# A change to a kernel

A Trainium2 kernel in raw Bass. Each change is traced through the code before it is run; then its result is given, and at the end why.

## The inputs

From the reference program:

~~~python
D_MODEL = 1024
BATCH = 1
SEQ = 256
DEPTH = 2
MIX_WIDTH = 2 * D_MODEL
RET_WIDTH = MIX_WIDTH // 4
SSD_WIDTH = MIX_WIDTH // 2
FOX_WIDTH = MIX_WIDTH // 4
RET_HEAD_DIM = 128
RET_HEADS = RET_WIDTH // RET_HEAD_DIM
SSD_HEAD_DIM = 64
SSD_HEADS = SSD_WIDTH // SSD_HEAD_DIM
SSD_GROUPS = 2
SSD_STATE = 128
CONV_K = 4
CONV_DIM = SSD_WIDTH + 2 * SSD_GROUPS * SSD_STATE
FOX_HEAD_DIM = 64
FOX_HEADS = FOX_WIDTH // FOX_HEAD_DIM
CHUNK = 128
Q_BLOCK = 128
ROPE_BASE = 10000.0
EPS = 1e-6
IN_SIZES = (RET_WIDTH, RET_WIDTH, RET_WIDTH, RET_WIDTH,
            CONV_DIM, SSD_HEADS, SSD_WIDTH,
            FOX_WIDTH, FOX_WIDTH, FOX_WIDTH, FOX_WIDTH,
            FOX_HEADS)
N_IN = sum(IN_SIZES)
IN_OFFSETS = tuple(int(v) for v in np.cumsum(IN_SIZES)[:-1])
GRID_W = 64
CTX_LEN = 256
CONV_DIM_2 = 512
CONV_K_2 = 31
MLSTM_HEADS = 4
MLSTM_DIM = 1024
MLSTM_HEAD_DIM = MLSTM_DIM // MLSTM_HEADS
MLSTM_CHUNK = 64
M_INIT = -1e30
ATTN_HEADS = 8
ATTN_KV_HEADS = 2
def setup_inputs(seed=0):
    out = dict(first_inputs(seed))
    for name, value in second_inputs(seed + 1).items():
        if name != "x":
            out[name + "_2"] = value
    return out
def setup_inputs(seed=0):
    import zlib
    import numpy as np
    out = dict(_drawn_inputs(seed))
    spreads = {}
    factors = {'norm_g': 5.324,
     'conv_b': 6.723,
     'd_skip': 9.439,
     'ssd_norm_g': 8.0,
     'b_forget': 3.666,
     'norm1_w_2': 7.552,
     'norm2_w_2': 6.51,
     'branch_gate_b_2': 8.0,
     'conv_dw_b_2': 8.0,
     'conv_ln_w_2': 8.0,
     'conv_ln_b_2': 8.0,
     'mlstm_norm_w_2': 8.0,
     'q_norm_w_2': 8.0,
     'k_norm_w_2': 8.0,
     'ffn_conv_b_2': 7.051}
    for name, (base, spread) in spreads.items():
        noise = np.random.default_rng([zlib.crc32(name.encode()), seed]).standard_normal(out[name].shape)
        drawn = base * np.exp(spread * noise) if base else spread * noise
        out[name] = jnp.asarray(drawn.astype(out[name].dtype))
    for name, factor in factors.items():
        out[name] = (out[name] * factor).astype(out[name].dtype)
    return out
~~~

## The kernel

This version passes the check below. Parts that the changes do not touch are left out, as marked.

~~~python
from contextlib import ExitStack
import numpy as np
import concourse.bass as bass
from concourse import mybir
F32 = mybir.dt.float32
F32R = mybir.dt.float32r
I32 = mybir.dt.int32
ALU = mybir.AluOpType
ACT = mybir.ActivationFunctionType
AX_X = mybir.AxisListType.X
P = 128
D = 1024
KT = D // P
SEQ = 256
CTX = 256
# ... lines 16 to 34 left out
TT = CTX + SEQ
# ... lines 36 to 188 left out
def main_slots(w):
# ... lines 190 to 209 left out
    for l in range(DEPTH):
# ... lines 211 to 221 left out
        for b, (name, nk) in enumerate((("w_conv_out_2", 4), ("w_attn_out_2", 4), ("w_mlstm_out_2", 8))):
            gate = (0, 2, 1)[b]
            for s in range(4):
                gates.append(whole(("bg", l, b, s), w["w_in_2"], l, BG + gate * D + s * 256))
# ... lines 226 to 234 left out
        for s in range(4):
            for part, nk in enumerate((8, 8, 6)):
                yield whole(("down", l, s, part), w["ffn_w_down_2"], l, s * 256, part * D, nk)
# ... lines 238 to 261 left out
    def step(self, *names):
        self.n += 1
        for name in names:
            self.found[name] = (self.key, self.n)
        return self.sems[self.key], 1
    def wait_ge(self, sem, value):
        if self.seen.get(id(sem), 0) < value:
            self.eng.wait_ge(sem, value)
            self.seen[id(sem)] = value
def program(nc, w, out, known):
# ... lines 272 to 274 left out
    with ctx:
# ... lines 276 to 278 left out
        ps = ctx.enter_context(nc.psum_tensor("ps", [P, 8, 512], F32))
# ... lines 280 to 355 left out
        A = Carve()
# ... lines 357 to 380 left out
        rms1 = A(SEQ)
# ... lines 382 to 397 left out
        fqT, fkT = xcT[:, 0:4, 0:CTX], xcT[:, 4:8, 0:CTX]
        xT = xcT[:, :, CTX:TT]
# ... lines 400 to 484 left out
        def when(name):
            if known is None:
                return sems["pe"], 0
            key, value = known[name]
            return sems[key], value
        @block.sync
        def _(sync):
# ... lines 492 to 521 left out
            for n in range(2 * ADA_FIRST + 1, len(slots)):
                if slots[n][0] == ("akv", 0, 0):
                    sp.wait_ge(*when(("full", ("foxs", DEPTH - 1, FOX_HEADS - 1))))
                    load("ctx_in", xcT[:, :, 0:CTX], w["ctx_t"], "ctx_in")
# ... lines 526 to 531 left out
        def _(tensor):
# ... lines 533 to 536 left out
            def unit(name, banks=None):
                banks = banks or rotation[0]
                b = banks[turn_of.get(banks, 0) % len(banks)]
                turn_of[banks] = turn_of.get(banks, 0) + 1
                if bank_owner[b] is not None:
                    pe.wait_ge(*when(("read", bank_owner[b])))
                bank_owner[b] = name
                units[name] = b
                return ps[:, b, :]
# ... lines 546 to 607 left out
            def group_spread(u, r, n):
                w = n // 4
                for g in range(4):
                    i = mm(u[:, g * w:(g + 1) * w], ident[:, g * 32:g * 32 + 1].to_broadcast([P, P]), r)
                return i
            def first_layer(l):
# ... lines 614 to 638 left out
                def project_tok(part, n):
                    for s in range(n):
                        wt = take((part, l, s))
                        if (part, s) == ("rv", 0):
                            u = unit(("nb1", l))
                            pe.wait_ge(*when(("rms1", l)))
                            group_spread(u, rms1[:, 0:SEQ // 4], SEQ).then_inc(*pe.step(("full", ("nb1", l))))
# ... lines 646 to 760 left out
                    tensor.transpose(u[:, SEQ:CAUSAL], s[:, SEQ:CAUSAL], ident).then_inc(*pe.step(("full", ("foxt", l, h))))
                def fox_values(h):
                    if h % 2 == 0:
                        unit(("foxo", l, h // 2), FOXO_BANKS)
                    u = ps[(h % 2) * 64:(h % 2 + 1) * 64, units[("foxo", l, h // 2)], 0:SEQ]
                    pe.wait_ge(*when(("fv", l, h // 4)))
                    pe.wait_ge(*when(("foxpT", l, h)))
                    mm(u, fv[:, 0, h * 64:(h + 1) * 64], fox_pT[:, h % 2, 0:SEQ], True, False)
                    mm(u[:, P:SEQ], fv[:, 1, h * 64:(h + 1) * 64], fox_pT[:, h % 2, SEQ:CAUSAL], False, True).then_inc(*pe.step(("foxv", l, h), ("full", ("foxo", l, h // 2))))
                def stats():
                    u = unit(("stats", l), FOXO_BANKS)
                    for h in range(RET_HEADS):
                        pe.wait_ge(*when(("retsq", l, h // 2)))
                        for b in range(2):
                            mm(u[:, 2 * h + b:2 * h + b + 1], k1[:, h, b * P:(b + 1) * P], one_col)
                    for b in range(2):
                        for t in range(KT):
                            pe.wait_ge(*when(("usq", l, t)))
                            i = mm(u[:, 8 + b:9 + b], xconv[:, t, b * P:(b + 1) * P], one_col, t == 0, t == KT - 1)
                    i.then_inc(*pe.step(("full", ("stats", l))))
                def spread(name, c0, n):
                    u = unit(name, FOX_BANKS)
                    pe.wait_ge(*when(("rstd_col", l)))
                    for c in range(n):
                        i = mm(u[:, c * P:(c + 1) * P], rstd_col[:, c0 + c:c0 + c + 1].to_broadcast([P, P]), ident)
                    i.then_inc(*pe.step(("full", name)))
                for t in range(KT):
                    ssd_step(t)
                def project_out(s, half, j):
                    name = ("wo", 1, l, s, half)
                    if j == 0:
                        take(name)
                        unit(("wo1", l, s, half), FOX_BANKS if half else WO_BANKS)
                    u = ps[:, units[("wo1", l, s, half)], j * SEQ:(j + 1) * SEQ]
                    i = split_strip(u, name, j, 0, mixed_low, half * KT, end=SEQ, high=[mixed_high(half * KT + k) for k in range(KT)])
                    i.then_inc(*pe.step(("used_half", half_no[name, j]), *([("full", ("wo1", l, s, half)), ("used", name)] if j else [])))
                for h in range(FOX_HEADS):
                    fox_turn(h)
                    if h + 2 < FOX_HEADS:
                        fox_scores(h + 2)
                    if h:
                        fox_values(h - 1)
                    project_out(h // 2, 0, h % 2)
                    if h == 0:
                        stats()
                    if h == 2:
                        spread(("ssdr", l), 8, 2)
                    if h in (5, 6):
                        spread(("retr", l, h - 5), 4 * (h - 5), 4)
                fox_values(FOX_HEADS - 1)
                for s in range(4):
                    for j in range(2):
                        project_out(s, 1, j)
            for l in range(DEPTH):
                first_layer(l)
            u = unit("ssqc")
            for t in range(KT):
                pe.wait_ge(*when(("sqc", t)))
                i = group_sum(u, ctx_sq[:, t, :], CTX, t)
            i.then_inc(*pe.step(("full", "ssqc")))
            u, ug = unit("ssqf"), unit("ssqg")
            for t in range(KT):
                pe.wait_ge(*when(("sqf", t)))
                i = group_sum(u, xconv[:, t, :], SEQ, t)
                pe.wait_ge(*when(("sqg", t)))
                ig = group_sum(ug, x_gained[:, t, :], SEQ, t)
            ig.then_inc(*pe.step(("full", "ssqf"), ("full", "ssqg")))
            def second_layer(l):
                lo = 0 if l < DEPTH - 1 else CTX
                width = TT - lo
                rotation[0] = tuple(range(8 if l else 7))
                def norm(i2, lo):
                    u = unit(("ssq2", l, i2))
                    for t in range(KT):
                        pe.wait_ge(*when(("sq2", l, i2, t)))
                        i = group_sum(u, hT[:, t, lo:TT], TT - lo, t)
# ... lines 837 to 848 stand in the diff
                    group_spread(u[:, lo:TT], rr[:, 0, 0:(TT - lo) // 4], TT - lo).then_inc(*pe.step(("full", ("nb", l, i2))))
                if l:
                    norm(0, 0)
                wt = take(("akv", l, 0))
                norm_spread(0, 0)
                u = unit(("ak", l))
                for k in range(KT):
                    pe.wait_ge(*when(("h2", l, 0, k)))
                    i = mm(u, wt[:, k, 0:P], hT[:, k, :], k == 0, k == KT - 1)
                i.then_inc(*pe.step(("full", ("ak", l))))
                u = unit(("av", l))
                for b in range(4):
                    for k in range(KT):
                        i = mm(u[:, b * P:(b + 1) * P], hT[:, k, b * P:(b + 1) * P], wt[:, k, P:2 * P], k == 0, k == KT - 1)
                i.then_inc(*pe.step(("full", ("av", l)), ("used", ("akv", l, 0))))
                def project_slot(part, s, lo, branch=()):
                    name = (part, l) + branch + (s,)
                    take(name)
                    for j in range(2):
                        strip_name = (part, l) + branch + (2 * s + j,)
                        u = unit(strip_name)
                        i = split_strip(u[:, lo:TT], name, j, lo)
                        i.then_inc(*pe.step(("full", strip_name), ("used", name), ("used_half", half_no[name, j])))
                        if j == 0:
                            ada_sums(name)
                def project(part, n, lo, begin=0):
                    for s in range(begin, n):
                        project_slot(part, s, lo)
                def project_values(n, banks=tuple(range(8))):
                    s, b2, b = n // 4, n // 2 % 2, n % 2
                    wt = take(("mv", l, s)) if n % 4 == 0 else slot_view(("mv", l, s))
                    u = ps[:, units[("mv", l, s, b2)], :] if b else unit(("mv", l, s, b2), banks)
                    at = (2 * b2 + b) * P
                    for k in range(KT):
                        pe.wait_ge(*when(("h_back", l, k)))
                        i = mm(u[:, b * 256:(b + 1) * 256], hT[:, k, at:at + P], wt[:, k, :], k == 0, k == KT - 1)
                    i.then_inc(*pe.step(("full", ("mv", l, s, b2)), ("used", ("mv", l, s))))
                for s in range(2):
                    for part in ("cug", "cua"):
                        project_slot(part, s, lo)
                take(("mg", l))
                u = unit(("mgraw", l))
                i = split_strip(u[0:16, :], ("mg", l), 0, 0)
                i.then_inc(*pe.step(("full", ("mgraw", l)), ("used", ("mg", l)), ("used_half", half_no[("mg", l), 0])))
                project("mk", 1, 0)
                for g in range(4):
                    u = unit(("mg", l, g))
                    pe.wait_ge(*when(("g_raw", l)))
                    mm(u[0:4, :], ident[0:16, g * 4:g * 4 + 4], g_raw).then_inc(*pe.step(("full", ("mg", l, g))))
                project("mk", 4, 0, 1)
                rotation[0] = tuple(range(8))
                project("aq", 2, lo)
                project("mq", 4, lo)
                u = unit(("mcol", l))
                pe.wait_ge(*when(("g_row", l, 0)))
                pe.wait_ge(*when(("g_row", l, 1)))
                for d in range(2):
                    for b in range(4):
                        at = (d * 4 + b) * 4
                        tensor.transpose(u[:, at:at + 4], g_c[:, d, b * P:(b + 1) * P], ident[0:4, 0:4])
                        i = tensor.transpose(u[:, 32 + at:36 + at], g_x[:, 2 * d + 1, b * P:(b + 1) * P], ident[0:4, 0:4])
                i.then_inc(*pe.step(("full", ("mcol", l))))
                u = unit(("kq", l))
                pe.wait_ge(*when(("aksq", l)))
                mm(u, const("blk"), sqt[:, 4, :]).then_inc(*pe.step(("full", ("kq", l))))
                for t in range(4):
                    u = unit(("qq", l, t))
                    pe.wait_ge(*when(("aqsq", l, t)))
                    mm(u[:, lo:TT], const("blk"), sqt[:, t, lo:TT]).then_inc(*pe.step(("full", ("qq", l, t))))
                for quarter in range(4):
                    project_values(quarter)
                u = unit(("rk2", l))
                pe.wait_ge(*when(("aknorm", l)))
                mm(u[:, 0:SEQ], const("rotb"), ak[:, CTX:TT]).then_inc(*pe.step(("full", ("rk2", l))))
                for i2 in range(2):
# ... lines 924 to 926 left out
                    mm(u, const("rotb"), aq[:, 2 * i2:2 * i2 + 2, CTX:TT]).then_inc(*pe.step(("full", ("rq2", l, i2))))
# ... lines 928 to 933 left out
                streams = [(CTX, TT)] if lo else [(0, CTX), (CTX, TT)]
# ... lines 935 to 987 left out
                def m_scores(hd):
                    for s in range(4):
                        a = lo if s < 2 else CTX
# ... lines 991 to 1120 left out
        def full(name):
            return ("full", name)
# ... lines 1123 to 1125 left out
        def _(scalar):
            a = Steps(scalar, "act", sems, found)
            def rms_root(unit_name, o, n, name, lo=0, hi=None):
                a.wait_ge(*when(full(unit_name)))
                scalar.activation(o, bank(unit_name)[:, lo:hi], ACT.Sqrt, scale=1.0 / n, bias=eps).then_inc(*a.step(name, read(unit_name)))
# ... lines 1131 to 1165 left out
            def first_layer(l):
# ... lines 1167 to 1173 left out
                rms_root(("ssq1", l), rms1[:, 0:SEQ // 4], D, ("root1", l), 0, SEQ // 4)
# ... lines 1175 to 1247 left out
                        scalar.activation(xs_tok[:, b, half * 512:(half + 1) * 512], bank(("xst", l, b, half)), ACT.Copy).then_inc(*a.step(("xst", l, b, half), read(("xst", l, b, half))))
                for i2 in range(2):
                    a.wait_ge(*when(("reto", l, i2)))
                    scalar.activation(k1[:, 2 * i2:2 * i2 + 2, :], q1[:, 2 * i2:2 * i2 + 2, :], ACT.Square).then_inc(*a.step(("retsq", l, i2)))
                def gate(part, s):
                    dst = {"z": zs, "rg": rgs, "fg": fgs}[part]
                    high_parts(one, half_no[(part, l, s), 1] + 2)
                    sums_out((part, l, s))
                    a.wait_ge(*when(full((part, l, s))))
                    scalar.activation(dst[:, 2 * s:2 * s + 2, :].rearrange("p a b -> p (a b)"), bank((part, l, s)), ACT.Silu).then_inc(*a.step((part, l, s), read((part, l, s))))
                def ssd_exp(h):
                    a.wait_ge(*when(("ssdd", l, h)))
                    scalar.activation(ssd_e[:, h % 4, :], ssd_e[:, h % 4, :], ACT.Exp).then_inc(*a.step(("ssde", l, h)))
                def u_done(t):
                    a.wait_ge(*when(("u", l, t)))
                    scalar.activation(xconv[:, t, :], mixed[:, t, :], ACT.Square).then_inc(*a.step(("usq", l, t)))
                    a.wait_ge(*when(("retv", l, RET_HEADS - 1)))
                    scalar.activation(mixed_high(t), mixed[:, t, :], ACT.Copy, scale=col(g1, "ssd_norm_g")[:, t:t + 1]).then_inc(*a.step(("h_high", "wo1", l, t)))
                ssd_exp(0)
                ssd_exp(1)
                for t in range(KT - 1):
                    ssd_exp(2 * t + 2)
                    raw_out(SSD_GATES[t][:1] + (l,) + SSD_GATES[t][1:])
                    ssd_exp(2 * t + 3)
                    gate(*SSD_GATES[t])
                    if t > 1:
                        u_done(t - 2)
                def fox_exps(h):
                    hb = h % 2
                    a.wait_ge(*when(("foxm", l, h)))
                    s = fox_s[:, hb, :]
                    scalar.activation(s[:, 0:P], s[:, 0:P], ACT.Exp, bias=fox_nm[:, hb, 0:1], accum_out=fox_sum[:, hb, 0:1]).then_inc(*a.step())
                    scalar.activation(s[:, P:CAUSAL], s[:, P:CAUSAL], ACT.Exp, bias=fox_nm[:, hb, 1:2], accum_out=fox_sum[:, hb, 1:2]).then_inc(*a.step(("foxe", l, h)))
                u_done(5)
                fox_exps(0)
                gate(*SSD_GATES[7])
                u_done(6)
                u_done(7)
                mixing = ("wo1", l)
                def mixed_highs(*tiles):
                    for t in tiles:
                        a.wait_ge(*when(("mixed", l, t)))
                        scalar.activation(mixed_high(t), mixed[:, t, :], ACT.Copy).then_inc(*a.step(("h_high", "wo1", l, t)))
                high_parts(mixing, half_no[("wo", 1, l, 0, 0), 1])
                for h in range(FOX_HEADS):
                    if h + 1 < FOX_HEADS:
                        fox_exps(h + 1)
                    a.wait_ge(*when(full(("foxt", l, h))))
                    if h >= 2:
                        a.wait_ge(*when(("foxv", l, h - 2)))
                    scalar.activation(fox_pT[:, h % 2, :], bank(("foxt", l, h))[:, 0:CAUSAL], ACT.Copy).then_inc(*a.step(("foxpT", l, h), read(("foxt", l, h))))
                    high_parts(mixing, half_no[("wo", 1, l, 0, 0), 0] + h + 2)
                    if h == 3:
                        a.wait_ge(*when(full(("ssdr", l))))
                        scalar.activation(rms1, bank(("ssdr", l))[:, 0:SEQ], ACT.Copy).then_inc(*a.step(("ssdr", l), read(("ssdr", l))))
                    if h == 1:
                        a.wait_ge(*when(full(("stats", l))))
                        u = bank(("stats", l))
                        scalar.activation(rstd_col[:, 0:8], u[:, 0:8], ACT.Sqrt, scale=1.0 / RET_DH, bias=eps).then_inc(*a.step())
                        scalar.activation(rstd_col[:, 8:10], u[:, 8:10], ACT.Sqrt, scale=1.0 / D, bias=eps).then_inc(*a.step(("rstd_root", l), read(("stats", l))))
                    if h == 4:
                        mixed_highs(12)
                    if h == 6:
                        mixed_highs(13)
                    if h == 7:
                        mixed_highs(8, 9, 10, 11, 14, 15)
                high_parts(mixing, last_half[mixing])
            for l in range(DEPTH):
                first_layer(l)
            a.wait_ge(*when("ctx_in"))
            a.wait_ge(*when(("ssdv", DEPTH - 1, KT - 1)))
            for t in range(KT):
                scalar.activation(ctx_sq[:, t, :], xcT[:, t, 0:CTX], ACT.Square).then_inc(*a.step(("sqc", t)))
            for t in range(KT):
                a.wait_ge(*when(("x1", DEPTH - 1, t)))
                scalar.activation(xconv[:, t, :], xT[:, t, :], ACT.Square).then_inc(*a.step(("sqf", t)))
# ... lines 1324 to 1331 stand in the diff
                g2 = f"p2a_{l}"
                def norm(i2, lo, streams):
                    for t in range(KT):
                        if i2:
                            a.wait_ge(*when(("x2", l, 0, t)))
                            a.wait_ge(*when(("used", ("bg", l, 2, 3))))
                        elif l:
                            a.wait_ge(*when(("x2", l - 1, 1, t)))
                            a.wait_ge(*when(("used", ("upg", l - 1, 10))))
                        else:
                            break
                        scalar.activation(hT[:, t, lo:TT], xcT[:, t, lo:TT], ACT.Square).then_inc(*a.step(("sq2", l, i2, t)))
                    if l or i2:
                        rms_root(("ssq2", l, i2), rr[:, 0, 0:(TT - lo) // 4], D, ("root2", l, i2), 0, (TT - lo) // 4)
                    high_parts(*((("mix", l), half_no[("cug", l, 0), 1]) if i2 == 0 else (("up", l), half_no[("upg", l, 0), 1])))
                    a.wait_ge(*when(("gain2", l, i2)))
                    for t in range(KT):
                        a.wait_ge(*when(("xn2", l, i2, t)))
                        for n, (c0, st) in enumerate(streams):
                            scalar.activation(hT[:, t, c0:c0 + 256], hT[:, t, c0:c0 + 256], ACT.Identity, scale=gain2[:, l, i2, t, st:st + 1], bias=mod2[:, l, i2 * 24 + t, st:st + 1]).then_inc(*a.step(("h2", l, i2, t)))
                norm(0, 0, [(CTX, 0), (0, 1)])
                a.wait_ge(*when(full(("ak", l))))
                scalar.activation(ak, bank(("ak", l)), ACT.Copy).then_inc(*a.step(("akraw", l), read(("ak", l))))
                a.wait_ge(*when(full(("av", l))))
                scalar.activation(av.rearrange("p a b -> p (a b)"), bank(("av", l)), ACT.Copy).then_inc(*a.step(("av", l), read(("av", l))))
                mix = ("mix", l)
                for s in range(2):
                    for j in range(2):
                        t = 2 * s + j
                        high_parts(mix, half_no[("cug", l, s), j] + 2)
                        a.wait_ge(*when(full(("cug", l, t))))
                        if t >= 2:
                            a.wait_ge(*when(("glu", l, t - 2)))
                        scalar.activation((em, dn)[t % 2][:, lo:TT], bank(("cug", l, t))[:, lo:TT], ACT.Sigmoid).then_inc(*a.step(("sigg", l, t), read(("cug", l, t))))
                if l:
                    a.wait_ge(*when(full(("down", l - 1, KT - 1))))
                high_parts(mix, half_no[("mg", l), 0] + 2)
                a.wait_ge(*when(full(("mgraw", l))))
                scalar.activation(g_raw, bank(("mgraw", l))[0:16, :], ACT.Copy).then_inc(*a.step(("g_raw", l), read(("mgraw", l))))
                def keys(t):
                    high_parts(mix, half_no[("mk", l, t // 2), t % 2] + 2)
                    if t % 2:
                        sums_out(("mk", l, t // 2))
                    else:
                        raw_out(("mk", l, t // 2))
                    a.wait_ge(*when(full(("mk", l, t))))
                    scalar.activation(mk[:, t, :], bank(("mk", l, t)), ACT.Copy, scale=M_DH ** -0.5).then_inc(*a.step(("mk", l, t), read(("mk", l, t))))
                keys(0)
                keys(1)
                for g in range(4):
                    a.wait_ge(*when(full(("mg", l, g))))
                    scalar.activation(g_x[:, g, :], bank(("mg", l, g))[0:4, :], ACT.Identity, bias=mgb[:, l, g:g + 1]).then_inc(*a.step(("g_x", l, g), read(("mg", l, g))))
                a.wait_ge(*when(("g_x", l, 3)))
                for d in range(2):
                    scalar.activation(g_e[:, d, :], g_x[:, 2 * d + 1, :], ACT.Abs).then_inc(*a.step(("g_abs", l)))
                a.wait_ge(*when(("g_abs", l)))
                for d in range(2):
                    scalar.activation(g_e[:, d, :], g_e[:, d, :], ACT.Exp, scale=-1.0).then_inc(*a.step(("g_exp", l)))
                a.wait_ge(*when(("g_exp", l)))
                for d in range(2):
                    scalar.activation(g_e[:, d, :], g_e[:, d, :], ACT.Ln, bias=1.0).then_inc(*a.step(("g_log", l, d)))
                for t in range(2, KT):
                    keys(t)
                for t in range(4):
                    high_parts(mix, half_no[("aq", l, t // 2), t % 2] + 2)
                    a.wait_ge(*when(full(("aq", l, t))))
                    scalar.activation(aq[:, t, lo:TT], bank(("aq", l, t))[:, lo:TT], ACT.Copy).then_inc(*a.step(("aqraw", l, t), read(("aq", l, t))))
                for t in range(KT):
                    high_parts(mix, half_no[("mq", l, t // 2), t % 2] + 2)
                    a.wait_ge(*when(full(("mq", l, t))))
                    scalar.activation(mq[:, t, lo:TT], bank(("mq", l, t))[:, lo:TT], ACT.Copy).then_inc(*a.step(("mq", l, t), read(("mq", l, t))))
                def values(quarter):
                    s, b2, b = quarter // 4, quarter // 2 % 2, quarter % 2
                    if b:
                        a.wait_ge(*when(full(("mv", l, s, b2))))
                        scalar.activation(mv[:, 2 * b2:2 * b2 + 2, s, 0:M_DH], bank(("mv", l, s, b2)).rearrange("p (a b) -> p a b", a=2), ACT.Copy).then_inc(*a.step(("mv", l, s, b2), read(("mv", l, s, b2))))
# ... lines 1408 to 1414 left out
                for t in range(5):
# ... lines 1416 to 1418 left out
                    rms_root(name, rr[:, t % 2, (lo if t else 0):TT], A_DH, ("hroot", l, t), lo if t else 0, TT)
# ... lines 1420 to 1424 left out
                att = [(CTX, TT)] if lo else [(0, CTX), (CTX, TT)]
# ... lines 1426 to 1493 left out
                rms_root(("lnq", l), rr[:, 0, lo:TT], 4 * P, ("lnroot", l), lo, TT)
# ... lines 1495 to 1502 left out
                views = [(1, CTX)] if lo else [(0, 0), (1, CTX)]
# ... lines 1504 to 1545 left out
        def _(vector):
# ... lines 1547 to 1578 left out
            def first_layer(l):
                g1 = f"p1_{l}"
                v.wait_ge(*when(("root1", l)))
                vector.reciprocal(rms1[:, 0:SEQ // 4], rms1[:, 0:SEQ // 4]).then_inc(*v.step(("rms1", l)))
# ... lines 1583 to 1751 left out
                def fox_prob(h):
                    hb = h % 2
                    v.wait_ge(*when(("foxe", l, h)))
                    vector.reciprocal(fox_sum[:, hb, :], fox_sum[:, hb, :]).then_inc(*v.step(("foxr", l, h)))
# ... lines 1756 to 1783 left out
                    v.wait_ge(*when(full(("retr", l, i2))))
                    v.wait_ge(*when(("rg", l, i2)))
                    o = q1[:, 2 * i2:2 * i2 + 2, :].rearrange("p a b -> p (a b)")
                    vector.tensor_tensor(o, o, bank(("retr", l, i2)), ALU.mult).then_inc(*v.step(("retn", l, i2), read(("retr", l, i2))))
                    v.wait_ge(*when(("retn", l, i2)))
                    t = KT + 2 * i2
                    vector.tensor_tensor(mixed[:, t:t + 2, :].rearrange("p a b -> p (a b)"), o, rgs[:, 2 * i2:2 * i2 + 2, :].rearrange("p a b -> p (a b)"), ALU.mult).then_inc(*v.step(("mixed", l, t), ("mixed", l, t + 1)))
                def weights_low_out(n):
                    n += half_no[("wo", 1, l, 0, 0), 0]
                    v.wait_ge(*when(("w_high", n)))
                    vector.tensor_tensor(half_low(n), half_raw(n), half_high(n).bitcast(F32), ALU.subtract).then_inc(*v.step(("w_low", n)))
                def add_out(s, half):
                    v.wait_ge(*when(full(("wo1", l, s, half))))
                    v.wait_ge(*when(("mod", 1, l, 24)))
                    if half == 0:
                        v.wait_ge(*when(("ssdr", l)))
                        v.wait_ge(*when(full(("stats", l))))
                    for j in range(2):
                        t = 2 * s + j
                        u, x, gate = bank(("wo1", l, s, half))[:, j * SEQ:(j + 1) * SEQ], xT[:, t, :], mod1[:, l, 16 + t:17 + t]
                        last = [read(("wo1", l, s, half))] if j else []
                        if half:
                            v.wait_ge(*when(("x1", l, t, 0)))
                            vector.scalar_tensor_tensor(out=x, in0=u, scalar=gate, in1=x, op0=ALU.mult, op1=ALU.add).then_inc(*v.step(("x1", l, t), *last))
                        else:
                            vector.scalar_tensor_tensor(out=xconv[:, t, :], in0=u, scalar=gate, in1=rms1, op0=ALU.mult, op1=ALU.mult).then_inc(*v.step(("wo1_ssd", l, t), *last))
                            v.wait_ge(*when(("wo1_ssd", l, t)))
                            vector.tensor_tensor(x, x, xconv[:, t, :], ALU.add).then_inc(*v.step(("x1", l, t, 0)))
                ssd_out(7)
                ssd_low(5)
                weights_low_out(0)
                ssd_low(6)
                ssd_low(7)
                if l == 0:
                    ada_mod(1, 0, 16, 24)
                for h in range(FOX_HEADS):
                    if h:
                        if h + 1 < FOX_HEADS:
                            fox_logits(h + 1)
                        fox_prob(h)
                    weights_low_out(h + 1)
                    if h == 2:
                        v.wait_ge(*when(("rstd_root", l)))
                        vector.reciprocal(rstd_col, rstd_col).then_inc(*v.step(("rstd_col", l)))
                    if h in (3, 5, 7):
                        fox_out(h // 2 - 1)
                    if h in (5, 7):
                        mixed_lows(12 + h // 2 - 2)
                    if h in (4, 6):
                        add_out(h // 2 - 2, 0)
                    if h in (6, 7):
                        ret_mix(h - 6)
                fox_out(3)
                mixed_lows(8, 9, 10, 11, 14, 15)
                add_out(2, 0)
                add_out(3, 0)
                if l + 1 < DEPTH:
                    v.wait_ge(*when(("foxpT", l, FOX_HEADS - 1)))
                    v.wait_ge(*when(full(("foxo", l, 3))))
                    vector.memset(xpad[:, :, 0:CONV_K - 1], 0.0).then_inc(*v.step(("pads", l + 1)))
                for s in range(4):
                    for n in range(9 + 2 * s, min(11 + 2 * s, 16)):
                        weights_low_out(n)
                    add_out(s, 1)
            vector.memset(xpad[:, :, 0:CONV_K - 1], 0.0).then_inc(*v.step("zeros"))
            for l in range(DEPTH):
                first_layer(l)
            v.wait_ge(*when(full("ssqg")))
            vector.tensor_copy(rms1[:, 192:256], bank("ssqg")[:, 0:64]).then_inc(*v.step("ssqg_in", read("ssqg")))
            v.wait_ge(*when("ssqg_in"))
            vector.scalar_tensor_tensor(out=rms1[:, 0:64], in0=bank("ssqf")[:, 0:64], scalar=EPS, in1=rms1[:, 192:256], op0=ALU.mult, op1=ALU.add).then_inc(*v.step("eps_ssq"))
            def second_layer(l):
                lo = 0 if l < DEPTH - 1 else CTX
                width = TT - lo
                streams = [(CTX, 0)] if lo else [(CTX, 0), (0, 1)]
# ... lines 1859 to 1865 stand in the diff
                    n = 2 if i2 == 0 else len(streams)
                    vector.scalar_tensor_tensor(
                        out=gain2[:, l, i2, :, 0:n], in0=mod2[:, l, i2 * 24 + 8:i2 * 24 + 16, 0:n], scalar=1.0,
                        in1=col(g2, name).rearrange("p (a b) -> p a b", b=1).to_broadcast([P, KT, n]), op0=ALU.add,
                        op1=ALU.mult).then_inc(*v.step(("gain2", l, i2)))
                def norm(i2, lo):
                    if l == 0 and i2 == 0:
                        first_norm()
                        return
                    v.wait_ge(*when(("root2", l, i2)))
                    r = rr[:, 0, 0:(TT - lo) // 4]
                    vector.reciprocal(r, r).then_inc(*v.step(("r2", l, i2)))
                    v.wait_ge(*when(full(("nb", l, i2))))
                    for t in range(KT):
                        names = [("xn2", l, i2, t)] + ([read(("nb", l, i2))] if t == KT - 1 else [])
                        vector.tensor_tensor(hT[:, t, lo:TT], xcT[:, t, lo:TT], bank(("nb", l, i2))[:, lo:TT], ALU.mult).then_inc(*v.step(*names))
                def first_norm():
                    v.wait_ge(*when(full(("nb", 0, 0))))
                    v.wait_ge(*when(("sqg", KT - 1)))
                    final_g = col("p0", "final_g")
                    u = bank(("nb", 0, 0))
                    for t in range(KT):
# ... lines 1888 to 1893 stand in the diff
                def split_high(phase, ready, lo):
                    for t in range(KT):
                        v.wait_ge(*when(ready + (t,)))
                        vector.tensor_copy(h_high[phase][:, t, lo:TT], hT[:, t, lo:TT]).then_inc(*v.step(("h_high", phase, l, t)))
                def split_low(phase, last_use, lo):
                    v.wait_ge(*when(full(last_use)))
                    for t in range(KT):
                        v.wait_ge(*when(("h_high", phase, l, t)))
                        vector.tensor_tensor(h_low[:, t, lo:TT], hT[:, t, lo:TT], h_high[phase][:, t, lo:TT].bitcast(F32), ALU.subtract).then_inc(*v.step(("h_low", phase, l, t)))
                def low_part(n):
                    if n <= last_half[split_part(split_halves[n][0])]:
                        v.wait_ge(*when(("w_high", n)))
                        vector.tensor_tensor(half_low(n), half_raw(n), half_high(n).bitcast(F32), ALU.subtract).then_inc(*v.step(("w_low", n)))
                norm(0, 0)
                if l:
                    v.wait_ge(*when(full(("down", l - 1, KT - 1))))
                mix_half = half_no[("cug", l, 0), 0]
                side = DW_K // 2
                first = 1 if lo else 0
                def glu(t):
                    v.wait_ge(*when(("sigg", l, t)))
                    v.wait_ge(*when(full(("cua", l, t))))
                    vector.tensor_tensor(glup[:, t, first:2, side:side + SEQ], bank(("cua", l, t))[:, lo:TT].rearrange("p (a b) -> p a b", b=SEQ), (em, dn)[t % 2][:, lo:TT].rearrange("p (a b) -> p a b", b=SEQ), ALU.mult).then_inc(*v.step(("glu", l, t), read(("cua", l, t))))
                taps_done = [0]
                def taps(n):
                    for m in range(taps_done[0], min(taps_done[0] + n, DW_T * DW_K)):
                        t, k = m // DW_K, m % DW_K
                        o = cacc[:, t, lo:TT].rearrange("p (a b) -> p a b", b=SEQ)
                        wk = col(f"p2b_{l}", "conv_dw_w_2")[:, k * DW_T + t:k * DW_T + t + 1]
                        x = glup[:, t, first:2, k:k + SEQ]
                        if k == 0:
                            v.wait_ge(*when(("glu", l, t)))
                            vector.tensor_scalar(o, x, wk, col(g2, "conv_dw_b_2")[:, t:t + 1], ALU.mult, ALU.add).then_inc(*v.step(("dw", l, t, k)))
                        else:
                            v.wait_ge(*when(("dw", l, t, k - 1)))
                            vector.scalar_tensor_tensor(out=o, in0=x, scalar=wk, in1=o, op0=ALU.mult, op1=ALU.add).then_inc(*v.step(("dw", l, t, k), *((("cacc", l, t),) if k == DW_K - 1 else ())))
                    taps_done[0] += n
                def gate_sums():
                    for d in range(2):
                        v.wait_ge(*when(("g_log", l, d)))
                        vector.scalar_tensor_tensor(out=g_e[:, d, :], in0=g_x[:, 2 * d + 1, :], scalar=0.0, in1=g_e[:, d, :], op0=ALU.min, op1=ALU.subtract).then_inc(*v.step(("g_lf", l, d)))
                        v.wait_ge(*when(("g_lf", l, d)))
                        runs = [slice(0, TT)] if d == 0 else [slice(CTX - 1, None, -1), slice(TT - 1, CTX - 1, -1)]
                        def scan(o, x, op0, op1, start, name):
                            for n, r in enumerate(runs):
                                length = TT if d == 0 else SEQ
                                data0 = one_col[0:4].to_broadcast([4, length]) if op0 == ALU.mult else x[:, r]
                                if n:
                                    v.wait_ge(*when(name + (n - 1,)))
                                vector.tensor_tensor_scan(o[:, r], data0, x[:, r], start if n == 0 else o[:, 0:1], op0, op1).then_inc(*v.step(name + (n,), name))
                        scan(g_x[:, 2 * d + 1, :], g_e[:, d, :], ALU.mult, ALU.add, 0.0, ("g_cum", l, d))
                        v.wait_ge(*when(("g_cum", l, d)))
                        vector.tensor_tensor(g_c[:, d, :], g_x[:, 2 * d, :], g_x[:, 2 * d + 1, :], ALU.subtract).then_inc(*v.step(("g_a", l, d)))
                        v.wait_ge(*when(("g_a", l, d)))
                        scan(g_e[:, d, :], g_c[:, d, :], ALU.max, ALU.max, -3e38, ("g_top", l, d))
                        v.wait_ge(*when(("g_top", l, d)))
                        vector.tensor_tensor(g_x[:, 2 * d + 1, :], g_x[:, 2 * d + 1, :], g_e[:, d, :], ALU.add).then_inc(*v.step(("g_row", l, d)))
                def gate_rows():
                    v.wait_ge(*when(("cacc", l, DW_T - 1)))
                    for d in range(2):
                        v.wait_ge(*when(("g_row", l, d)))
                        vector.tensor_copy(a_row[:, d, :], g_e[:, d, :]).then_inc(*v.step(("a_row", l, d)))
                split_high("mix", ("h2", l, 0), 0)
                for n in range(3):
                    low_part(mix_half + n)
                split_low("mix", ("av", l), 0)
                vector.memset(glup[:, :, :, :], 0.0).then_inc(*v.step(("gzero", l)))
                v.wait_ge(*when(("gzero", l)))
                low_part(mix_half + 3)
                glu(0)
                low_part(mix_half + 4)
                glu(1)
                low_part(mix_half + 5)
                low_part(mix_half + 6)
                taps(4)
# ... lines 1969 to 1986 left out
                for t in range(5):
# ... lines 1988 to 1990 left out
                    vector.reciprocal(r, r).then_inc(*v.step(("hr", l, t)))
# ... lines 1992 to 1999 left out
                vector.tensor_tensor(ak[:, CTX:TT], ak[:, CTX:TT], axc, ALU.mult).then_inc(*v.step(("rk_c", l)))
                v.wait_ge(*when(("rk_c", l)))
                vector.tensor_tensor(ak[:, CTX:TT], ak[:, CTX:TT], rk, ALU.add).then_inc(*v.step(("akrope", l)))
                for i2 in range(2):
                    two = lambda x: x.rearrange("p (a b) -> p a b", a=1).to_broadcast([P, 2, SEQ])
                    x = aq[:, 2 * i2:2 * i2 + 2, CTX:TT]
# ... lines 2006 to 2013 left out
                att = [(CTX, TT)] if lo else [(0, CTX), (CTX, TT)]
# ... lines 2015 to 2025 left out
                def att_prob(n):
                    h, c0, nk = jobs[n]
                    for b in range(2):
                        at = 2 * (n % 2) + b
                        v.wait_ge(*when(("atte", l, n, b)))
                        vector.reciprocal(a_sum[:, at:at + 1], a_sum[:, at:at + 1]).then_inc(*v.step(("attr", l, n, b)))
# ... lines 2032 to 2072 left out
                def m_outs(hd, d):
# ... lines 2074 to 2083 left out
                    vector.reciprocal(r, r).then_inc(*v.step(("mrec", l, hd, d)))
# ... lines 2085 to 2109 left out
                vector.reciprocal(m_sq[:, lo // P:4], m_sq[:, lo // P:4]).then_inc(*v.step(("mhr", l)))
# ... lines 2111 to 2120 left out
                vector.reciprocal(rr[:, 0, lo:TT], rr[:, 0, lo:TT]).then_inc(*v.step(("lnr", l)))
# ... lines 2122 to 2255 left out
def m_range(d, s, lo):
# ... lines 2257 to 2260 left out
    return CTX, (s + 1) * P
# ... lines 2262 to 2268 left out
def kernel(**inputs):
# ... lines 2270 to 2275 left out
    arrays["ctx_t"] = np.ascontiguousarray(inputs["ctx_2"][0].T.reshape(KT, P, CTX).transpose(1, 0, 2))
# ... lines 2277 to 2284 left out
    return np.ascontiguousarray(done.transpose(2, 1, 0)).reshape(1, SEQ, D)
~~~

## The check

Each version is built for the chip and then run in the instruction-level simulator with its race detector on. The run must end, and the outputs must be finite and agree with the reference within bounds. A version can fail by a data race, a semaphore race, a deadlock, NaN or inf, wrong values, a read of memory that it has not written, or a refusal by the build. The simulator fills memory that was never written with NaN and refuses most reads of bytes that still belong to an earlier tile.

## Change 1, to the kernel above

~~~diff
--- before.py
+++ after.py
@@ -837,12 +837,13 @@
                     i.then_inc(*pe.step(("full", ("ssq2", l, i2))))
                 def norm_spread(i2, lo):
                     if l == 0 and i2 == 0:
+                        u = unit(("nb", l, i2))
+                        pe.wait_ge(*when("rmsg"))
+                        group_spread(u[:, 0:CTX], rms1[:, 64:128], CTX)
+                        group_spread(u[:, CTX:TT], rms1[:, 0:64], SEQ).then_inc(*pe.step(("full", ("nb", l, i2))))
                         u = unit("nbf")
                         pe.wait_ge(*when("rmsf"))
-                        group_spread(u[:, 0:SEQ], rms1[:, 64:128], SEQ).then_inc(*pe.step(("full", "nbf")))
-                        u = unit(("nb", l, i2))
-                        group_spread(u[:, 0:CTX], rms1[:, 128:192], CTX)
-                        group_spread(u[:, CTX:TT], rms1[:, 0:64], SEQ).then_inc(*pe.step(("full", ("nb", l, i2))))
+                        group_spread(u[:, 0:SEQ], rms1[:, 128:192], SEQ).then_inc(*pe.step(("full", "nbf")))
                         return
                     u = unit(("nb", l, i2))
                     pe.wait_ge(*when(("r2", l, i2)))
@@ -1324,8 +1325,8 @@
                 scalar.activation(x_gained[:, t, :], xT[:, t, :], ACT.Square, scale=col("p0", "final_g")[:, t:t + 1]).then_inc(*a.step(("sqg", t)))
             a.wait_ge(*when("eps_ssq"))
             scalar.activation(rms1[:, 0:64], rms1[:, 0:64], ACT.Sqrt, scale=1.0 / D, bias=const("eps_eps")).then_inc(*a.step("rootg"))
-            rms_root("ssqf", rms1[:, 64:128], D, "rootf", 0, 64)
-            rms_root("ssqc", rms1[:, 128:192], D, "rootc", 0, 64)
+            rms_root("ssqc", rms1[:, 64:128], D, "rootc", 0, 64)
+            rms_root("ssqf", rms1[:, 128:192], D, "rootf", 0, 64)
             def second_layer(l):
                 lo = 0 if l < DEPTH - 1 else CTX
                 streams = [(CTX, 0)] if lo else [(CTX, 0), (0, 1)]
@@ -1859,7 +1860,9 @@
                 g2 = f"p2a_{l}"
                 if l == 0:
                     v.wait_ge(*when("rootc"))
-                    vector.reciprocal(rms1[:, 0:192], rms1[:, 0:192]).then_inc(*v.step("rmsf"))
+                    vector.reciprocal(rms1[:, 0:128], rms1[:, 0:128]).then_inc(*v.step("rmsg"))
+                    v.wait_ge(*when("rootf"))
+                    vector.reciprocal(rms1[:, 128:192], rms1[:, 128:192]).then_inc(*v.step("rmsf"))
                 ada_mod(2, l, 0, 48)
                 v.wait_ge(*when(("mod", 2, l, 48)))
                 for i2, name in enumerate(("norm1_w_2", "norm2_w_2")):
@@ -1888,6 +1891,7 @@
                         vector.tensor_tensor(hT[:, t, 0:CTX], xcT[:, t, 0:CTX], u[:, 0:CTX], ALU.mult).then_inc(*v.step(("xn2", 0, 0, t, 0)))
                         names = [("xn2", 0, 0, t)] + ([read(("nb", 0, 0))] if t == KT - 1 else [])
                         vector.scalar_tensor_tensor(out=hT[:, t, CTX:TT], in0=xT[:, t, :], scalar=final_g[:, t:t + 1], in1=u[:, CTX:TT], op0=ALU.mult, op1=ALU.mult).then_inc(*v.step(*names))
+                    v.wait_ge(*when(full("nbf")))
                     for t in range(KT):
                         names = [("xfin", t)] + ([read("nbf")] if t == KT - 1 else [])
                         vector.scalar_tensor_tensor(out=xT[:, t, :], in0=xT[:, t, :], scalar=final_g[:, t:t + 1], in1=bank("nbf")[:, 0:SEQ], op0=ALU.mult, op1=ALU.mult).then_inc(*v.step(*names))
~~~

### Trace

1. The diff, in order.
- PE `norm_spread(0, 0)`: `unit(("nb", 0, 0))` is now taken before `unit("nbf")`. The nb spread waits on the new name `rmsg` and reads `rms1[:, 64:128]` for context; nbf waits on `rmsf` and reads `rms1[:, 128:192]`.
- ACT: `rootc` moves ahead of `rootf`. ssqc goes to columns 64:128 and ssqf to 128:192.
- Vector, before `ada_mod(2, ...)`: one reciprocal over 0:192 becomes 0:128 (`rmsg`) and, after a wait on `rootf`, 128:192 (`rmsf`).
- Vector `first_norm`: a wait on `full("nbf")` is added before the xfin loop.

2. Column contents. Before `second_layer`, `ssqg_in` writes `rms1[:, 192:256]` and `eps_ssq` writes `rms1[:, 0:64]`. ACT turns 0:64 into a root (`rootg`), then writes 64:128 from ssqc and 128:192 from ssqf. Each source slice is 64 wide (`0, 64`) and each destination is 64 wide. PE reads 64:128 for `u[:, 0:CTX]`, which is context; 0:64 for `u[:, CTX:TT]`, the gained norm; and 128:192 for nbf, the final norm. Writers and readers agree on all three. In `group_spread`, n = 256 gives w = 64, and g = 0..3 fills columns 0:64 up to 192:256 of its target, so r must have 64 columns. It does in each of the three changed calls.

3. Does the reciprocal over 0:128 see both roots? It waits on `rootc`, which is an ACT step later than `rootg` on the same counter. The Trainium skill's PSUM page says that ScalarE's queue is strict FIFO, and every ACT instruction here increments the one semaphore `sems["act"]`. With `rootg` at value n, `rootc` is n+1 and `rootf` is n+2. A counter at n+1 needs `rootg` and `rootc` both counted, since `rootf` is queued behind them. 0:128 is therefore complete.

4. Does that reciprocal overlap the ACT write for `rootf`? This concurrency is new. The reciprocal touches columns 0:128 and `rootf` writes 128:192: disjoint bytes. The second reciprocal begins only after `v.wait_ge(*when("rootf"))`. With `Steps.wait_ge`, `seen` for the act semaphore holds n+1 after the first wait, so n+2 is a real wait and is not skipped. The two reciprocals share no column, so no wait between them is needed. Both are in-place vector operations on SBUF fp32, in the same form as before.

5. ACT writes against older users of rms1. Could the new order write 64:128 or 128:192 while something still reads them? The old readers are `add_out` with `in1=rms1` on vector and the nb1 spread on PE. ACT waits on `eps_ssq` first, a vector step issued after every `add_out`, on a strict FIFO engine whose steps share one counter. nb1's PE spread reads only `rms1[:, 0:64]`, and its result has been used long before. Both new ranges stand behind the same wait, so swapping them changes nothing here. `eps_ssq` reads 192:256, which neither root writes.

6. PE reads against vector writes. The nb spreads read 0:128 after `rmsg`, the step of the reciprocal that wrote them. While PE reads these, vector may write 128:192, and ACT may already have done so: disjoint. The nbf spread reads 128:192 after `rmsf`. `rmsf` follows `rmsg` on the vector counter, so that wait is not skipped either.

7. Banks. `rotation[0]` is `tuple(range(8 if l else 7))`, so at l = 0 the turn runs over seven banks. Take turn i: nb now gets bank i mod 7 and nbf bank (i+1) mod 7, the reverse of before. Following units keep their banks because two turns are still consumed. Could nb land on a bank ACT or vector still reads? `unit` waits on `("read", bank_owner[b])` before use, with owners kept per bank across rotations.
 The delicate owner is ssqf, with two readers: vector in `eps_ssq`, and ACT in `rootf`, which records `read("ssqf")`. ACT issues `rootf` only after its wait on `eps_ssq`, so `read("ssqf")` covers both readers. If nb lands there, PE waits for `rootf`. If nb is elsewhere, PE writes a different bank while ACT reads ssqf, and the PSUM page says that different banks run clean.
 For ssqg, `ssqg_in` records the read, and only vector reads it. ssqc has only ACT's `rootc`.

8. Can PE's wait on an owner's read close a cycle? `rootc` needs `full("ssqc")`, and `rootf` needs `full("ssqf")`; PE issues both before `second_layer`. Neither root needs nb or nbf. Vector's reciprocals need only the roots. PE nb needs `rmsg`, and PE nbf needs `rmsf`, issued on vector before `first_norm`. Vector then waits for full nb and later full nbf; PE reaches nbf right after nb and needs nothing from the loop between. PE's next demand is `("h2", 0, 0, k)`, from ACT's affine, which needs `xn2` and `gain2`, both issued on vector before or ahead of the nbf wait. No cycle appears.

9. Does `first_norm` see its operands? The hT loop waits on `full(("nb", 0, 0))`, attached to the last matmul of the second spread; the first spread precedes it, and the TensorE page says that matmuls complete in program order. Formerly that wait also covered nbf, since nbf was earlier on PE. That cover is gone, because nbf is now later. The added `v.wait_ge(*when(full("nbf")))` stands before the first `bank("nbf")` read. Its PE value exceeds that of nb, so it is effective. `bank("nbf")` resolves through `units`, filled under the same key.

10. In-place xT. For t = 0, 3 and 7 alike, hT columns CTX:TT are read from xT in the first loop; of the two loops only the second writes xT. ACT's reads of xT for `sqf` and `sqg` end at `("sqg", 7)`, which the unchanged wait covers. hT writes begin after nb is full, and PE's `group_sum` reads of `ctx_sq`, `xconv` and `x_gained` precede nb in PE order. Whatever those areas alias, that order has not loosened. ACT's `rootf` cannot overlap the hT writes: vector waits on `rootf` before its second reciprocal, ahead of `first_norm`. It touches rms1, the ssqf bank and a constant, none written by the hT loop as named; the layout by `Carve` is left out.

11. Releasing banks. `read(("nb", 0, 0))` is recorded on t = 7 of the hT loop and `read("nbf")` on t = 7 of the xfin loop. Later units on either bank wait by owner name, so the swapped banks remain protected. While vector reads nb, PE may write nbf: turns i and i+1 are different banks modulo 7, hence no collision.

12. New and moved names. `rmsg` is produced once, by the first reciprocal, and awaited once in the printed code; `rmsf`, `rootc` and `rootf` each keep one producer. Values come from the recorded `known` table by name, so the extra vector step renumbers consistently. Matmul flags for the two halves of nb are the same calls in the same sequence inside one unit, and nothing accumulates across them.

13. Weighing. Column assignment, root order, reciprocals, bank ownership and the lost nbf cover all close. The riskiest new access is vector's read of `bank("nbf")`, once implied by nb; the added `v.wait_ge(*when(full("nbf")))` closes it. The next is the nb spread before `rootf` has finished, closed by disjoint columns and by `unit`'s wait on the bank's owner. What remains open is only left-out code that might rely on the old columns or order. The forecast is that the version passes.

Verdict before the run: it passes the check (chance of passing: 95 in 100).

### Result

The version passed the check. It also gave the right result on a Trainium2 chip.

## Why change 1 passed

A near version failed with a data race:

~~~text
PsumBankConflict: PSUM bank conflict (core 0): DVE READ(ps) and the earlier PE WRITE(ps) both use PSUM bank 3, partitions 0-31, and nothing orders them: the earlier instruction is PE instruction #4062 and engine DVE is only synchronized with PE instructions through #4058.
Prior Instruction I-5336 :  PE Matmult out=[dt.float32@ps_set+1728:[[4096, 128], [1, 64]]] in=[dt.float32@arena_set+25216:[[26910, 128], [1, 64]], dt.float32@cst_set+96:[[1701, 128], [0, 128]]] start_tensor_calc=True stop_tensor_calc=True tile_size=(128, 128) tile_position=(0, 0)  update:S[pe_steps]++1
[cut]
~~~

From that version to this one:

~~~diff
--- before.py
+++ after.py
@@ -1892,4 +1892,5 @@
                         names = [("xn2", 0, 0, t)] + ([read(("nb", 0, 0))] if t == KT - 1 else [])
                         vector.scalar_tensor_tensor(out=hT[:, t, CTX:TT], in0=xT[:, t, :], scalar=final_g[:, t:t + 1], in1=u[:, CTX:TT], op0=ALU.mult, op1=ALU.mult).then_inc(*v.step(*names))
+                    v.wait_ge(*when(full("nbf")))
                     for t in range(KT):
                         names = [("xfin", t)] + ([read("nbf")] if t == KT - 1 else [])
~~~

The weak spot is the vector read of `bank("nbf")` in the xfin loop of `first_norm`. Before the change, PE filled nbf first and nb second, so `v.wait_ge(*when(full(("nb", 0, 0))))` covered both. The change issues nbf after nb, and that wait now stops one spread short. The added `v.wait_ge(*when(full("nbf")))` supplies the missing order.

The near version differs only by that line. Its message has DVE synchronized with PE only through #4058, while the earlier PE write is #4062, a `Matmult` into PSUM bank 3 whose stationary operand is broadcast with step 0, the shape `group_spread` issues. Four matmuls separate the two numbers, which is one `group_spread`: #4058 is likely the last of nb and #4062 the last of nbf. The DVE read is likely the first xfin `scalar_tensor_tensor`; the message names no line for it.

The rule, that a bank and 32-partition quadrant shared by two engines need an order between them, stands in the message and on the PSUM page. The rest holds by column: `rmsg` covers `rms1[:, 0:128]`, while `rootf` and the second reciprocal touch only 128:192.

The trace in hindsight. The forecast was right. Step 9 decided it: the cover of nbf by the nb wait is gone, and the added wait stands before the first `bank("nbf")` read. The near version's run confirms that this line is needed. Recounted: four slices of 64 columns per spread, disjoint ranges 0:128 and 128:192, two consecutive turns of a seven-bank rotation; these agree with the code. Step 10 left the `Carve` layout open and step 13 left-out users of the old columns; the pass settles both for the simulator, and the chip run gave the right result. Step 12's `known` table rests partly on left-out lines.

To carry over. When a change reorders two producers on one engine, check each consumer whose wait named only the formerly later one, since that wait no longer covers the other; here the consumer needed its own wait on `full("nbf")` before reading that PSUM bank.
